# A change to a kernel

A Trainium2 kernel in raw Bass. Each change is traced through the code before it is run; then its result is given, and at the end why.

## The inputs

From the reference program:

~~~python
D_MODEL = 2048
BATCH = 1
SEQ = 256
DEPTH = 1
N_MIXERS = 4
HEAD_DIM = 128
N_HEADS = D_MODEL // HEAD_DIM
Q_BLOCK = 128
EPS = 1e-6
FOX_FGATE_BIAS = 2.0
MLA_Q_RANK = 512
MLA_KV_RANK = 512
MLA_NOPE = 128
MLA_ROPE = 64
MLA_V = 128
ROPE_THETA = 10000.0
SGU_CHUNK = 128
SGU_WIDTH = D_MODEL
SGU_GROUP_DIM = 128
SGU_GROUPS = SGU_WIDTH // SGU_GROUP_DIM
D_FF = 5632
CONV_WIDTH = 3
CHUNK = 64
HG_HEADS = 8
HG_DK = 128
HG_DV = 128
HG_WIDTH = HG_HEADS * HG_DV
AT_HEADS = 16
AT_DH = 64
AT_WIDTH = AT_HEADS * AT_DH
LEFT_CHUNKS = 8
BAND = (LEFT_CHUNKS + 1) * CHUNK
REL_CLIP = 256
N_REL = 2 * REL_CLIP + 1
D_FF_2 = 4 * D_MODEL
N_BRANCH = 2
D_IN = 4 * HG_WIDTH + 3 * AT_WIDTH + N_BRANCH * D_MODEL
SPLIT_POINTS = (HG_WIDTH, 2 * HG_WIDTH, 3 * HG_WIDTH, 4 * HG_WIDTH,
                4 * HG_WIDTH + AT_WIDTH, 4 * HG_WIDTH + 2 * AT_WIDTH, 4 * HG_WIDTH + 3 * AT_WIDTH)
_drawn_inputs = setup_inputs
def setup_inputs(seed=0):
    out = dict(first_inputs(seed))
    for name, value in second_inputs(seed + 1).items():
        if name != "x":
            out[name + "_2"] = value
    return out
def setup_inputs(seed=0):
    import zlib
    import numpy as np
    out = dict(_drawn_inputs(seed))
    spreads = {}
    factors = {'ffn_conv_b': 7.111,
     'hg_norm_w_2': 25.502,
     'rel_bias_2': 24.554,
     'norm_mix_w_2': 6.469,
     'norm_mlp_w_2': 16.437,
     'norm_final_w_2': 7.393}
    for name, (base, spread) in spreads.items():
        noise = np.random.default_rng([zlib.crc32(name.encode()), seed]).standard_normal(out[name].shape)
        drawn = base * np.exp(spread * noise) if base else spread * noise
        out[name] = __import__('jax').numpy.asarray(drawn.astype(out[name].dtype))
    for name, factor in factors.items():
        out[name] = (out[name] * factor).astype(out[name].dtype)
    return out
~~~

## The kernel

This version passes the check below. Parts that the changes do not touch are left out, as marked.

~~~python
from contextlib import ExitStack
import numpy as np
import concourse.bass as bass
from concourse import mybir
ALU = mybir.AluOpType
ACT = mybir.ActivationFunctionType
AX_X = mybir.AxisListType.X
F32 = mybir.dt.float32
F32R = mybir.dt.float32r
U8 = mybir.dt.uint8
P = 128
T = 256
TT = T // P
D = 2048
KT = D // P
EPS = 1e-6
BIG = 1e30
CW = 512
JT = CW // P
RING = 4
AHEAD = RING - 1
SLOT_K = 2
SPC = KT // SLOT_K
NCH = D // CW
FOX_H = 16
GROUPS = FOX_H // JT
D_FF = 5632
FFN1 = D_FF // CW
HG_H = 8
HG_W = HG_H * P
AT_H = 16
AT_D = 64
AT_W = AT_H * AT_D
REL = 256
LEVELS = 8
D_FF_2 = 4 * D
FFN2 = D_FF_2 // CW
C_ID, C_CAUSAL, C_BAND, C_END = 0, 128, 384, 640
# ... lines 39 to 56 left out
    def __init__(self, eng, sem):
        self.eng, self.sem, self.base, self.n = eng, sem, 0, 0
    def link(self, ins):
        ins.then_inc(self.sem, 1)
        self.n += 1
        self.eng.wait_ge(self.sem, self.base + self.n)
    def enter(self, i, first, per):
        self.start, self.per = self.n, per
        self.base, self.n = (i - first) * per + self.start, 0
    def leave(self, passes):
        assert self.n == self.per, (self.n, self.per)
        self.base, self.n = 0, self.start + passes * self.per
def build_program(nc, a, out):
    with ExitStack() as ctx:
        def sb(name, shape, dt=F32):
            return ctx.enter_context(nc.sbuf_tensor(name, shape, dt))
        def sem(name):
            return ctx.enter_context(nc.semaphore(name))
# ... lines 75 to 77 left out
        A_hi, A_lo = sb("A_hi", [P, KT, T], F32R), sb("A_lo", [P, KT, T], F32R)
        B_hi, B_lo = sb("B_hi", [P, KT, T], F32R), sb("B_lo", [P, KT, T], F32R)
        C_hi, C_lo = sb("C_hi", [P, JT, T], F32R), sb("C_lo", [P, JT, T], F32R)
# ... lines 81 to 90 left out
        ident = const[:, C_ID:C_ID + P]
        def unit(k):
            return scratch[:, k, :]
        rstd = small[:, 0:2]
# ... lines 95 to 106 left out
        f_bias = small[:, 98:114]
        mean_t = small[:, 130:138]
        wait_slot = small[:, 143:144]
        acc = ctx.enter_context(nc.psum_tensor("acc", [P, 8, CW], F32))
        BK = [(0, 1), (2, 3), (4, 5), (6, 7)]
        D1_BANKS = [BK[0], BK[1], BK[0], BK[3]]
        D2_BANKS, D2_LAST = [BK[1], BK[3], BK[0], BK[1]], [BK[0], BK[3], BK[1], BK[0]]
        turn_ps = acc[:, 4:6, :].rearrange("p b c -> p (b c)")
        pair3 = acc[:, 6:8, :].rearrange("p b c -> p (b c)")
        landed = [sem(f"landed{i}") for i in range(RING)]
        w_hi_ready, w_lo_ready, slot_done = sem("w_hi_ready"), sem("w_lo_ready"), sem("slot_done")
        x_in = [sem(f"x_in{c}") for c in range(NCH)]
        ident_in, const_in, tab_in, f_kept = sem("ident_in"), sem("const_in"), sem("tab_in"), sem("f_kept")
        f_in, late_in, level_in, gain_in = sem("f_in"), sem("late_in"), sem("level_in"), sem("gain_in")
        bias_in = [sem("bias_in0"), sem("bias_in1")]
        lb_shift, lb_exp, f_z = sem("lb_shift"), sem("lb_exp"), sem("f_z")
        product, gated_hi, squared, merge_read = sem("product"), sem("gated_hi"), sem("squared"), sem("merge_read")
        hg_gated = sem("hg_gated")
        out_sent, hg_gain_in, levels_made = sem("out_sent"), sem("hg_gain_in"), sem("levels_made")
        tabs_turned, tabs_kept, f_turned = sem("tabs_turned"), sem("tabs_kept"), sem("f_turned")
        f_hi, f_lo = sem("f_hi"), sem("f_lo")
        z1_half, z1_first = sem("z1_half"), sem("z1_first")
        turned, turn_act, turn_dve = sem("turned"), sem("turn_act"), sem("turn_dve")
        squares, sums, rstd_ready = sem("squares"), sem("sums"), sem("rstd_ready")
        z1_out, res1_out, up1_out, down1_out = sem("z1_out"), sem("res1_out"), sem("up1_out"), sem("down1_out")
        z2_out, merged_out, res2_out = sem("z2_out"), sem("merged_out"), sem("res2_out")
        up2_out, down2_out = sem("up2_out"), sem("down2_out")
        head_sums, head_rstd, head_normed = sem("head_sums"), sem("head_rstd"), sem("head_normed")
        f_log, log_f, cum_turned, cum_kept = (
            sem("f_log"), sem("log_f"), sem("cum_turned"), sem("cum_kept"))
        qk_turned, qk_kept = sem("qk_turned"), sem("qk_kept")
        cum_out, gate_in, bias_made = sem("cum_out"), [sem(f"gate_in{g}") for g in range(GROUPS)], sem("bias_made")
        scored, masked, exped, probs = sem("scored"), sem("masked"), sem("exped"), sem("probs")
        probs_turned, probs_kept, mixed = sem("probs_turned"), sem("probs_kept"), sem("mixed")
# ... lines 141 to 150 left out
        def rounds(slots):
            assert slots % RING == 0
            return slots // RING
# ... lines 154 to 161 left out
        R7 = R6 + rounds(NCH * SPC)
        B7 = rounds(SPC + NCH * JT // SLOT_K)
        R_END = R7 + FFN2 * B7
        F1 = rounds(3 * SPC)
        U1 = rounds(2 * SPC)
        U2 = rounds(SPC)
        TN_X, TN_RES1, TN_FFN1, TN_DOWN1 = 0, 4, 8, 8 + 2 * FFN1
        TN_HG = TN_DOWN1 + 4
        TN_MERGE, TN_RES2, TN_FFN2 = TN_HG + 6, TN_HG + 10, TN_HG + 14
# ... lines 171 to 173 left out
        GATE_COL = [4 * HG_W + 3 * AT_W + k * CW for k in range(8)]
# ... lines 175 to 177 left out
        HG_AT = [18, 54]
        AT_AT = [92, 132]
# ... lines 180 to 192 left out
        def at_steps(p):
            steps = []
            for g, b in enumerate(AT_AT):
                for j in range(8):
                    for kind, at in (("mix", 2 * j + 5), ("turn_p", 2 * j + 3), ("score", 2 * j + 1)):
                        if p == b + at:
                            steps.append((kind, g, j))
                for j in range(0, 8, 2):
                    if p == b + 2 * j - 1:
                        steps.append(("turn_qk", g, j))
            return steps
        def fox_steps(p, last=False):
            at = {"mix": 5, "turn_p": 3, "score": 1, "turn_qk": 0} if last else \
                 {"mix": 8, "turn_p": 5, "score": 3, "turn_qk": 1}
            return [(kind, j) for kind in ("mix", "turn_p", "score", "turn_qk") for j in range(JT)
                    if p == 2 * j + at[kind]]
        stage_q, stage_k = unit(0), unit(1)
# ... lines 210 to 220 left out
        cum_rows = nc.dram_tensor("cum_rows", (FOX_H, 3, P), F32, kind="Internal").ap()
# ... lines 222 to 227 left out
        q2T, k2T = unit(6)[:, 0:T], unit(6)[:, T:3 * T].rearrange("p (u t) -> p u t", u=2)
        h_q, h_k, run, rest = unit(4), unit(5), unit(6), unit(7)
        h_v, h_g = unit(8), unit(9)
        Z = [unit(10), unit(11)]
        near, far = unit(12), unit(13)[:, 0:CW]
        GATE_U = [8, 9, 10, 11, 12, 13, 14, 4]
        gain_out = scratch[:, 4:6, :].rearrange("p u c -> p (u c)")
        @block.sync
        def _(sp):
            x = a["x"].rearrange("b (t p) d -> p (b t) d", p=P)
            def load(R, p, w, row, col, wait=True):
                ring = p % RING
                if wait:
                    sp.wait_ge(w_lo_ready, RING * R + p - AHEAD)
                src = w[row:row + SLOT_K * P, bass.ds(col, CW)].rearrange("(k p) n -> p k n", p=P)
                sp.dma_start(raw[:, ring, :].rearrange("p (k n) -> p k n", k=SLOT_K), src).then_inc(landed[ring], 16)
            def fox_body(R, g, first=False):
                for k in range(3):
                    for s in range(SPC):
                        p = k * SPC + s
                        if first and p < NCH:
                            c = slice(p * CW, (p + 1) * CW)
                            sp.dma_start(resid[:, :, c], x[:, :, c]).then_inc(x_in[p], 16)
                        load(R, p, a["w1"], s * SLOT_K * P, g * CW + k * D, wait=not (first and p < RING))
            fox_body(R1, 0, first=True)
            with sp.Fori(1, GROUPS) as g:
                fox_body(R1 + F1 * g, g)
            for p, (c, k) in enumerate(OUT1):
                load(R2, p, a["wo1"], k * SLOT_K * P, c * CW)
            def ups1(R, i):
                for k in range(2):
                    for s in range(SPC):
                        load(R, k * SPC + s, a["up1"], s * SLOT_K * P, i * CW + k * D_FF)
            def downs(R, p0, w, i):
                for n in range(NCH):
                    for s in range(JT // SLOT_K):
                        rows = w[bass.ds(i * CW + s * SLOT_K * P, SLOT_K * P), n * CW:(n + 1) * CW]
                        p = p0 + n * (JT // SLOT_K) + s
                        sp.wait_ge(w_lo_ready, RING * R + p - AHEAD)
                        sp.dma_start(raw[:, p % RING, :].rearrange("p (k n) -> p k n", k=SLOT_K),
                                     rows.rearrange("(k p) n -> p k n", p=P)).then_inc(landed[p % RING], 16)
            ups1(R3, 0)
            with sp.Fori(1, FFN1) as i:
                R = R3 + U1 + B3 * (i - 1)
# ... lines 272 to 278 left out
                for s in range(SPC):
                    w, r = (a["wa"], s) if s < SPC // 2 else (a["wb"], s - SPC // 2)
                    load(R5, n * SPC + s, w, r * SLOT_K * P, n * CW)
            for n in range(NCH):
                for s in range(SPC):
                    load(R6, n * SPC + s, a["wo2"], s * SLOT_K * P, n * CW)
            def ups2(R, i):
                for s in range(SPC):
                    load(R, s, a["up2"], s * SLOT_K * P, i * CW)
            ups2(R7, 0)
            with sp.Fori(1, FFN2) as i:
                R = R7 + U2 + B7 * (i - 1)
                ups2(R, i)
                downs(R, SPC, a["down2"], i - 1)
            downs(R_END - 2, 0, a["down2"], FFN2 - 1)
            o = out.rearrange("b (t p) d -> p (b t) d", p=P)
            for k in range(2 * TT):
                t, v = k % 2, slice(k // 2 * D // 2, (k // 2 + 1) * D // 2)
                sp.wait_ge(final_ready[t], k // 2 + 1)
                sp.dma_start(o[:, t, v], resid[:, t, v]).then_inc(out_sent, 16)
            sp.wait_ge(out_sent, 2 * TT * 16)
        @block.tensor
        def _(pe):
            def gemm(R, p, hi, lo, kp, banks, first, last, late=None, half=None):
                pe.wait_ge(w_lo_ready, RING * R + p + 1)
                ring = p % RING
                for t in range(TT):
                    if late and t == 1:
                        pe.wait_ge(*late)
                    for kk in range(SLOT_K):
                        kt = kp * SLOT_K + kk
                        wh, wl = (w[:, ring, kk * CW:(kk + 1) * CW] for w in (w_hi, w_lo))
                        o, ts = acc[:, banks[t], :], slice(t * P, (t + 1) * P)
                        pe.matmul(o, hi[:, kt, ts], wh, start=first and kk == 0, stop=False)
                        pe.matmul(o, hi[:, kt, ts], wl, start=False, stop=False)
                        m = pe.matmul(o, lo[:, kt, ts], wh, start=False, stop=last and kk == SLOT_K - 1)
                    if half and t == 0:
                        m.then_inc(half, 1)
                m.then_inc(slot_done, 1)
            def turn(src, n):
                pe.wait_ge(turn_act, n)
                pe.wait_ge(turn_dve, n)
                for j in range(JT):
                    for t in range(TT):
                        m = pe.transpose(turn_ps[:, j * T + t * P:j * T + (t + 1) * P], src(t, j), ident)
                m.then_inc(turned, 1)
            def halves(u):
                return lambda t, j: u[:, t * CW + j * P:t * CW + (j + 1) * P]
            def chunk_of_resid(c):
                return lambda t, j: resid[:, t, c * CW + j * P:c * CW + (j + 1) * P]
# ... lines 329 to 361 left out
            def cumulate():
                pe.wait_ge(log_f, 1)
                pe.wait_ge(late_in, 16)
                pe.matmul(acc[0:FOX_H, 7, 0:T], logf[:, 0, :], until, start=True, stop=False)
                pe.matmul(acc[0:FOX_H, 7, P:T], logf[:, 1, :], until[:, 0:P], start=False, stop=True).then_inc(cum_turned, 1)
            def scores(n, q, k):
                pe.wait_ge(masked, n)
                for t in range(TT):
                    o = acc[:, 6, t * P:t * P + (t + 1) * P]
                    m = pe.matmul(o, q[:, t * P:(t + 1) * P], k[:, 0:(t + 1) * P], start=True, stop=True)
                m.then_inc(scored, 1)
            def turn_probs(n, buf):
                pe.wait_ge(probs, n + 1)
                pe.wait_ge(probs_kept, n)
                for c in range(3):
                    m = pe.transpose(acc[:, 7, c * P:(c + 1) * P], prob[:, buf, c * P:(c + 1) * P], ident)
                m.then_inc(probs_turned, 1)
# ... lines 379 to 457 left out
            def downs(R, p0, banks, free, ready, steps=None, operand=(C_hi, C_lo)):
                for q in range(2 * NCH):
                    n, s = divmod(q, 2)
                    if steps:
                        steps(q)
                    if q == 0:
                        pe.wait_ge(*ready)
                    if s == 0 and free[n]:
                        pe.wait_ge(*free[n])
                    gemm(R, p0 + q, *operand, s, banks[n], s == 0, s == 1)
            ups1(R3, 0, first=True)
            def pass1(R, i, steps=None):
                ups1(R, i)
                downs(R, 2 * SPC, D1_BANKS, [(up1_out, 2 * i + 1), (up1_out, 2 * i + 2), (down1_out, 4 * i - 3), None],
                      (gated, i), steps)
                pe.wait_ge(down1_out, 4 * i - 1)
            def last_turn1(q):
                if q == 2:
                    pe.wait_ge(up1_out, 2 * FFN1)
                    turn(halves(stage_q), TN_FFN1 + 2 * FFN1 - 1)
            def down1_steps(q):
                if q >= 3 and q % 2 == 1:
                    m = (q - 3) // 2
                    pe.wait_ge(down1_out, 4 * (FFN1 - 1) + m + 1)
                    turn(chunk_of_resid(m), TN_DOWN1 + m)
# ... lines 483 to 509 left out
            def hg_mix(g):
                pe.wait_ge(lv_kept, (LEVELS + 1) * (g + 1))
                pe.wait_ge(z2_out, 4 * g + 3)
                v = halves(h_v)
                for j in range(JT):
                    pe.matmul(pair3[:, j * P:(j + 1) * P], near[:, 2 * j * P:(2 * j + 1) * P], v(0, j),
                              start=True, stop=True)
                for j in range(JT):
                    o = pair3[:, CW + j * P:CW + (j + 1) * P]
                    pe.matmul(o, far[:, j * P:(j + 1) * P], v(0, j), start=True, stop=False)
                    m = pe.matmul(o, near[:, (2 * j + 1) * P:(2 * j + 2) * P], v(1, j), start=False, stop=True)
                m.then_inc(hg_mixed, 1)
# ... lines 522 to 552 left out
            for p in range(Z2 * SPC):
# ... lines 554 to 573 left out
                if p == 0:
                    pe.wait_ge(down1_out, 4 * FFN1 - 1)
                    pe.wait_ge(turn_dve, TN_DOWN1 + 3)
                if p == 6:
                    pe.wait_ge(turn_dve, TN_DOWN1 + 4)
                if s == 0 and c >= 2:
                    pe.wait_ge(z2_out, c - 1)
                gemm(R4, p, A_hi, A_lo, s, BK[c % 2], s == 0, s == SPC - 1)
            H = SPC // 2
            for p in range(NCH * SPC):
# ... lines 584 to 587 left out
                if p == 0:
                    pe.wait_ge(z2_out, Z2 - 1)
                    pe.wait_ge(turn_dve, TN_HG + 6)
                if p == H:
                    pe.wait_ge(z2_out, Z2)
                    pe.wait_ge(mixed_lo, FOX_H + AT_H // 2)
                if s % H == 0 and n:
                    pe.wait_ge(merge_read, 2 * n - 1 + s // H)
                gemm(R5, p, B_hi, B_lo, s, BK[s // H], s % H == 0, s % H == H - 1)
            for p in range(NCH * SPC):
# ... lines 598 to 604 left out
                if p == 0:
                    pe.wait_ge(turn_dve, TN_MERGE + 3)
                if p == 6:
                    pe.wait_ge(turn_dve, TN_MERGE + 4)
                if s == 0:
                    if n < 2:
                        pe.wait_ge(merge_read, 2 * NCH - 1 + n)
                    else:
                        pe.wait_ge(res2_out, n - 1)
                gemm(R6, p, A_hi, A_lo, s, BK[n % 2], s == 0, s == SPC - 1)
            def ups2(R, i, first=False):
                for p in range(SPC):
                    if first:
                        if p == 0:
                            pe.wait_ge(res2_out, 3)
                            pe.wait_ge(turn_dve, TN_RES2 + 3)
                        if p == 2:
                            pe.wait_ge(res2_out, 4)
                            turn(chunk_of_resid(3), TN_RES2 + 3)
                        if p == 6:
                            pe.wait_ge(turn_dve, TN_RES2 + 4)
                    elif p == 2:
                        pe.wait_ge(squared, i)
                        turn(halves(stage_q), TN_FFN2 + i - 1)
                    gemm(R, p, B_hi, B_lo, p, BK[3 if first else 0], p == 0, p == SPC - 1)
            ups2(R7, 0, first=True)
            def pass2(R, i, ready, steps=None):
                ups2(R, i)
                downs(R, SPC, D2_BANKS, [None, None, (up2_out, i + 1), (down2_out, 4 * i - 3)],
                      ready, steps)
                pe.wait_ge(down2_out, 4 * i - 1)
            def last_turn2(q):
                if q == 3:
                    pe.wait_ge(squared, FFN2)
                    turn(halves(stage_q), TN_FFN2 + FFN2 - 1)
            with pe.Fori(1, FFN2 - 1) as i:
                pass2(R7 + U2 + B7 * (i - 1), i, (turn_dve, TN_FFN2 + i))
            pass2(R_END - 2 - B7, FFN2 - 1, (turn_dve, TN_FFN2 + FFN2 - 1), last_turn2)
            ND2 = 4 * (FFN2 - 1)
            downs(R_END - 2, 0, D2_LAST, [None, None, (down2_out, ND2), (down2_out, ND2 + 1)],
                  (turn_dve, TN_FFN2 + FFN2), None, (A_hi, A_lo))
        @block.scalar
        def _(act):
            chain = Chain(act, act_self)
            def split(R, p):
                q = p + AHEAD
                act.wait_ge(landed[q % RING], 16 * (R + q // RING + 1))
                if not (isinstance(R, int) and R + q // RING == 0):
                    act.wait_ge(slot_done, RING * R + p)
                act.activation(w_hi[:, q % RING, :], raw[:, q % RING, :], ACT.Copy).then_inc(w_hi_ready, 1)
            def evacuate(dst, banks, scale, after, done, func=ACT.Copy, half=None, first=None):
                for t in range(TT):
                    if half and t == 0:
                        act.wait_ge(*half)
                    elif not half and t == 0 or half and t == 1:
                        act.wait_ge(slot_done, after)
                    m = act.activation(dst[:, t * CW:(t + 1) * CW], acc[:, banks[t], :], func, scale=scale[:, t:t + 1])
                    if first and t == 0:
                        m.then_inc(first, 1)
                m.then_inc(done, 1)
            def square(k, c):
                act.wait_ge(squares, NCH * k + c)
                for t in range(TT):
                    m = act.activation(junk[:, :], resid[:, t, c * CW:(c + 1) * CW], ACT.Square, scale=D ** -0.5,
                                       accum_out=ssq[:, t * NCH + c:t * NCH + c + 1])
                    if t < TT - 1:
                        chain.link(m)
                m.then_inc(squares, 1)
            def operand(n, hi, kt, g=None):
                act.wait_ge(turned, n + 1)
                if g is None:
                    m = act.activation(hi[:, kt:kt + JT, :].rearrange("p k t -> p (k t)"), turn_ps, ACT.Copy)
                else:
                    for j in range(JT):
                        m = act.activation(hi[:, kt + j, :], turn_ps[:, j * T:(j + 1) * T], ACT.Copy,
                                           scale=gain[:, g + kt + j:g + kt + j + 1])
                m.then_inc(turn_act, 1)
            def softmax(n, buf):
                act.wait_ge(masked, n + 1)
                for t in range(TT):
                    v = prob[:, buf, t * P:t * P + (t + 1) * P]
                    m = act.activation(v, v, ACT.Exp, scale=-1.0, bias=least[:, 2 * buf + t:2 * buf + t + 1],
                                       accum_out=psums[:, 2 * buf + t:2 * buf + t + 1])
                m.then_inc(exped, 1)
            def keep_probs(n):
                act.wait_ge(probs_turned, n + 1)
                act.wait_ge(mixed, n)
                act.activation(pT[:, :], acc[:, 7, 0:3 * P], ACT.Copy).then_inc(probs_kept, 1)
            def keep_mix(n, nth, dst):
                act.wait_ge(mixed, n + 1)
                act.activation(dst, acc[:, 5, 0:T].unsqueeze(1), ACT.Copy).then_inc(mixed_hi, 1)
# ... lines 696 to 792 left out
            def conv_tap(i, half, dst, n):
                act.wait_ge(turned, n + 1)
                for j in range(JT):
                    col = JT * i + j + half * (D_FF // P)
                    m = act.activation(dst[:, j * T:(j + 1) * T], turn_ps[:, j * T:(j + 1) * T], ACT.Identity,
                                       scale=conv[:, 2, bass.ds(col, 1)], bias=conv[:, 3, bass.ds(col, 1)])
                m.then_inc(turn_act, 1)
            def conv_value(i):
                conv_tap(i, 1, u_T, TN_FFN1 + 2 * i + 1)
            def gated_value(i, hi=C_hi):
                act.wait_ge(product, i + 1)
                act.activation(hi[:, 0:JT, :].rearrange("p k t -> p (k t)"), u_T, ACT.Copy).then_inc(gated_hi, 1)
# ... lines 805 to 827 left out
            with act.Fori(1, FFN1 - 1) as i:
                R = R3 + U1 + B3 * (i - 1)
# ... lines 830 to 905 left out
            for p in range(Z2 * SPC):
# ... lines 907 to 912 left out
                if step:
                    g, kind, k = step
                    if kind in ("turn_q", "turn_f"):
                        f = kind == "turn_f"
                        act.wait_ge(turned, TN_HG + 3 * g + f + 1)
                        act.wait_ge(turn_dve, TN_HG + 3 * g + f)
                        if g:
                            act.wait_ge(hg_gated, g)
                            act.wait_ge(hg_sums, g)
                        act.activation(unit(14), turn_ps, ACT.Sigmoid).then_inc(turn_act, 1)
                    if kind == "mix":
                        act.wait_ge(hg_mixed, g + 1)
                        act.wait_ge(hg_gated, g + 1)
                        act.activation(unit(14), pair3, ACT.Square, scale=P ** -0.5).then_inc(hg_square, 1)
                    if kind == "turn_y":
                        operand(TN_HG + 3 * g + 2, B_hi, g * JT)
# ... lines 929 to 945 left out
                n, s = divmod(p, SPC)
                if p == 2:
                    operand(TN_MERGE + NCH - 1, A_hi, (NCH - 1) * JT)
                if p == 2 + SPC * n and n:
                    operand(TN_RES2 + n - 1, B_hi, (n - 1) * JT, G_MLP2)
                    square(3, n - 1)
            def ups2(R, i, first=False):
                for p in range(SPC):
                    split(R, p)
                    if first and p == 2:
                        operand(TN_RES2 + 3, B_hi, 3 * JT, G_MLP2)
                        square(3, 3)
                        act.wait_ge(rstd_ready, 4)
                    if not first and p == 2:
                        act.wait_ge(slot_done, RING * R)
                        operand(TN_FFN2 + i - 1, C_hi, 0)
                if not first:
                    act.wait_ge(turned, TN_FFN2 + i)
                evacuate(stage_q, BK[3 if first else 0], rstd, RING * R + SPC, up2_out, ACT.Relu)
            ups2(R7, 0, first=True)
            with act.Fori(1, FFN2 - 1) as i:
                R = R7 + U2 + B7 * (i - 1)
                ups2(R, i)
                for q in range(2 * NCH):
                    split(R, SPC + q)
            ups2(R_END - 2 - B7, FFN2 - 1)
            for q in range(2 * NCH):
                split(R_END - 4, q)
                if q == 3:
                    operand(TN_FFN2 + FFN2 - 1, A_hi, 0)
            for q in range(2 * NCH):
                if q + AHEAD < 2 * NCH:
                    split(R_END - 2, q)
                if q % 2 == 1:
                    act.wait_ge(down2_out, 4 * (FFN2 - 1) + q // 2 + 1)
                    square(4, q // 2)
            act.wait_ge(rstd_ready, 5)
            act.wait_ge(gained, NCH)
            for k in range(2):
                v = resid[:, 1, k * D // 2:(k + 1) * D // 2]
                act.activation(v, v, ACT.Copy, scale=rstd[:, 1:2]).then_inc(final_ready[1], 1)
        @block.vector
        def _(dve):
            chain = Chain(dve, dve_self)
            f32 = lambda ap: ap.bitcast(F32)
            def split(R, p):
                q = p + AHEAD
                dve.wait_ge(w_hi_ready, RING * R + q + 1)
                dve.tensor_tensor(w_lo[:, q % RING, :], raw[:, q % RING, :], f32(w_hi[:, q % RING, :]),
                                  ALU.subtract).then_inc(w_lo_ready, 1)
            def operand(n, hi, lo, kt, g=None):
                dve.wait_ge(turn_act, n + 1)
                if g is None:
                    m = dve.tensor_tensor(flat(lo[:, kt:kt + JT, :]), turn_ps, f32(flat(hi[:, kt:kt + JT, :])), ALU.subtract)
                else:
                    for j in range(JT):
                        m = dve.scalar_tensor_tensor(
                            out=lo[:, kt + j, :], in0=turn_ps[:, j * T:(j + 1) * T],
                            scalar=gain[:, g + kt + j:g + kt + j + 1], in1=f32(hi[:, kt + j, :]),
                            op0=ALU.mult, op1=ALU.subtract)
                m.then_inc(turn_dve, 1)
            def flat(v):
                return v.rearrange("p k t -> p (k t)")
            def sum_squares(k):
                dve.wait_ge(squares, NCH * (k + 1))
                dve.tensor_reduce(ssum, ssq.rearrange("p (t c) -> p t c", t=TT), AX_X, ALU.add).then_inc(sums, 1)
            def add_chunk(c, banks, after, done):
                dve.wait_ge(slot_done, after)
                v = resid[:, :, c * CW:(c + 1) * CW]
                dve.tensor_tensor(v, v, acc[:, banks[0]:banks[1] + 1, :], ALU.add).then_inc(done, 1)
            def heads_of(u):
                return u.rearrange("p (h d) -> p h d", d=P)
# ... lines 1018 to 1033 left out
            def keep_mix(nth, hi, lo):
                dve.wait_ge(mixed_hi, nth + 1)
                dve.tensor_tensor(lo, acc[:, 5, 0:T].unsqueeze(1), f32(hi), ALU.subtract).then_inc(mixed_lo, 1)
# ... lines 1037 to 1080 left out
            def head_squares(u, nth):
                dve.wait_ge(z1_out, nth)
                chain.link(dve.scalar_tensor_tensor(out=sq_sb, in0=u, scalar=1.0 / P, in1=u,
                                                    op0=ALU.mult, op1=ALU.mult))
                dve.tensor_reduce(head_ss, heads_of(sq_sb), AX_X, ALU.add).then_inc(head_sums, 1)
            def head_norm(u, nth):
                dve.wait_ge(head_rstd, nth)
                dve.tensor_tensor(heads_of(u), heads_of(u), head_rs.unsqueeze(2).to_broadcast([P, 2 * JT, P]),
                                  ALU.mult).then_inc(head_normed, 1)
            def mask_gates(g):
                dve.wait_ge(gate_in[g], 16)
                v = gates[:, g * JT:(g + 1) * JT, 0:3:2, :]
                mask = const[:, C_CAUSAL + P:C_CAUSAL + 2 * P].unsqueeze(1).unsqueeze(1).to_broadcast([P, JT, 2, P])
                chain.link(dve.tensor_tensor(v, v, mask, ALU.add))
            def fox_step(kind, g, j):
                n = JT * g + j
                if kind == "score":
                    mask_scores(n, j % 2, lambda t: gates[:, n, t:2 * t + 1, :].rearrange("p b c -> p (b c)"))
                if kind == "mix":
                    keep_mix(n, B_hi[:, bass.ds(n, 1), :], B_lo[:, bass.ds(n, 1), :])
# ... lines 1101 to 1135 left out
            def conv_taps(i, half, dst, n):
                dve.wait_ge(turn_act, n + 1)
                for d in (1, 2):
                    for j in range(JT):
                        col = JT * i + j + half * (D_FF // P)
                        v = dst[:, j * T + d:(j + 1) * T]
                        m = dve.scalar_tensor_tensor(out=v, in0=turn_ps[:, j * T:(j + 1) * T - d],
                                                     scalar=conv[:, 2 - d, bass.ds(col, 1)], in1=v,
                                                     op0=ALU.mult, op1=ALU.add)
                    if d == 1:
                        chain.link(m)
                m.then_inc(turn_dve, 1)
            def value_steps(step, i, hi=C_hi, lo=C_lo):
                if step == 0:
                    conv_taps(i, 1, u_T, TN_FFN1 + 2 * i + 1)
                if step == 1:
                    gated_product(i)
                if step == 2:
                    dve.wait_ge(gated_hi, i + 1)
                    dve.tensor_tensor(flat(lo[:, 0:JT, :]), u_T, f32(flat(hi[:, 0:JT, :])), ALU.subtract).then_inc(gated, 1)
            def gated_product(i):
                dve.wait_ge(turn_dve, TN_FFN1 + 2 * i + 2)
                dve.tensor_tensor(u_T, u_T, g_T, ALU.mult).then_inc(product, 1)
            def ups1(R, i, first=False):
                for p in range(2 * SPC):
                    split(R, p)
                    if first and p == 2:
                        operand(TN_RES1 + 3, A_hi, A_lo, 3 * JT, G_FFN)
                        sum_squares(1)
                    if not first and 1 <= p <= 3:
                        value_steps(p - 1, i - 1)
                    if p == 10:
                        conv_taps(i, 0, g_T, TN_FFN1 + 2 * i)
                        dve.wait_ge(gate_sig, i + 1)
                        chain.link(dve.tensor_tensor(g_T, g_T, s_T, ALU.mult))
            def downs(R, p0, banks, done, ahead=True, steps=None):
                for q in range(2 * NCH):
                    if ahead or q + AHEAD < 2 * NCH:
                        split(R, p0 + q)
                    if steps:
                        steps(q)
                    if q % 2 == 1:
                        add_chunk(q // 2, banks[q // 2], RING * R + p0 + q + 1, done)
            ups1(R3, 0, first=True)
            with dve.Fori(1, FFN1 - 1) as i:
                chain.enter(i, 1, 3)
                R = R3 + U1 + B3 * (i - 1)
# ... lines 1183 to 1187 left out
            def down1_steps(q):
                if q >= 3 and q % 2 == 1:
                    m = (q - 3) // 2
                    operand(TN_DOWN1 + m, A_hi, A_lo, m * JT, G_MIX2)
            downs(R4 - 2, 0, D1_BANKS, down1_out, steps=down1_steps)
            def blocks_of(u, h):
                return u.rearrange("p (b u h) -> p b u h", u=2, h=h)
# ... lines 1195 to 1221 left out
            for p in range(Z2 * SPC):
# ... lines 1223 to 1257 left out
                for g, b in enumerate(HG_AT):
                    if p == b + 32:
                        dve.wait_ge(hg_rstd, g + 1)
                        dve.wait_ge(hg_gated, g + 1)
                        chain.link(dve.tensor_tensor(heads_of(Z[0]), heads_of(pair3),
                                                     head_rs.unsqueeze(2).to_broadcast([P, 2 * JT, P]), ALU.mult))
                        dve.tensor_tensor(Z[0], Z[0], h_g, ALU.mult).then_inc(hg_normed, 1)
                    if p == b + 34:
                        operand(TN_HG + 3 * g + 2, B_hi, B_lo, g * JT)
                    if p == 4 * SPC * (g + 1):
                        dve.wait_ge(hg_sig, g + 1)
                        chain.link(dve.tensor_tensor(h_g, h_g, unit(14), ALU.mult))
                        dve.tensor_tensor(heads_of(h_g), heads_of(h_g),
                                          hg_gain[:, :].unsqueeze(1).to_broadcast([P, 2 * JT, P]),
                                          ALU.mult).then_inc(hg_gated, 1)
                for g, at in enumerate((AT_AT[0] - 1, AT_AT[0] + 24)):
                    if p == at:
# ... lines 1275 to 1285 left out
            H = SPC // 2
            for p in range(NCH * SPC):
# ... lines 1288 to 1291 left out
                if s % H == H - 1:
                    k = s // H
                    dve.wait_ge(gate2_sig, n + 1)
                    dve.wait_ge(slot_done, RING * R5 + p + 1)
                    if k == 0 and n:
                        dve.wait_ge(turned, TN_MERGE + n)
                    g3 = unit(GATE_U[n + NCH * k]).rearrange("p (t c) -> p t c", t=TT)
                    dve.tensor_tensor((stage_q, stage_k)[k].rearrange("p (t c) -> p t c", t=TT), g3,
                                      acc[:, 2 * k:2 * k + 2, :], ALU.mult).then_inc(merge_read, 1)
                    if k == 1:
                        dve.wait_ge(merge_read, 2 * n + 2)
                        dve.tensor_tensor(stage_q, stage_q, stage_k, ALU.add).then_inc(merged_out, 1)
            for p in range(NCH * SPC):
                split(R6, p)
                n, s = divmod(p, SPC)
                if p == 2:
                    operand(TN_MERGE + NCH - 1, A_hi, A_lo, (NCH - 1) * JT)
                if p == 2 + SPC * n and n:
                    operand(TN_RES2 + n - 1, B_hi, B_lo, (n - 1) * JT, G_MLP2)
                if s == SPC - 1:
                    add_chunk(n, BK[n % 2], RING * R6 + p + 1, res2_out)
            def ups2(R, i, first=False):
                for p in range(SPC):
                    split(R, p)
                    if first and p == 2:
                        operand(TN_RES2 + 3, B_hi, B_lo, 3 * JT, G_MLP2)
                        sum_squares(3)
                    if not first and p == 2:
                        operand(TN_FFN2 + i - 1, C_hi, C_lo, 0)
                dve.wait_ge(up2_out, i + 1)
                dve.tensor_tensor(stage_q, stage_q, stage_q, ALU.mult).then_inc(squared, 1)
            ups2(R7, 0, first=True)
            with dve.Fori(1, FFN2 - 1) as i:
                R = R7 + U2 + B7 * (i - 1)
                ups2(R, i)
                downs(R, SPC, D2_BANKS, down2_out)
            ups2(R_END - 2 - B7, FFN2 - 1)
            downs(R_END - 4, 0, D2_BANKS, down2_out,
                  steps=lambda q: q == 3 and operand(TN_FFN2 + FFN2 - 1, A_hi, A_lo, 0))
            def gain_chunk(c):
                dve.wait_ge(squares, NCH * 4 + c + 1)
                v = slice(c * CW, (c + 1) * CW)
                dve.tensor_tensor(resid[:, :, v], resid[:, :, v], gain_out[:, v].unsqueeze(1).to_broadcast([P, TT, CW]),
                                  ALU.mult).then_inc(gained, 1)
            dve.wait_ge(gain_in, 16)
            downs(R_END - 2, 0, D2_LAST, down2_out, ahead=False,
                  steps=lambda q: q in (3, 5) and gain_chunk(q // 2 - 1))
            gain_chunk(NCH - 2)
            sum_squares(4)
            gain_chunk(NCH - 1)
            dve.wait_ge(rstd_ready, 5)
            dve.wait_ge(gained, NCH)
            for k in range(2):
                v = resid[:, 0, k * D // 2:(k + 1) * D // 2]
                dve.tensor_scalar(v, v, rstd[:, 0:1], None, ALU.mult).then_inc(final_ready[0], 1)
        @block.gpsimd
        def _(pool):
            chain = Chain(pool, pool_self)
            pool.memset(nothalf, -0.5).then_inc(filled, 1)
            pool.memset(eps, EPS).then_inc(filled, 1)
            pool.memset(junk[:, :], 0.0).then_inc(filled, 1)
            pool.wait_ge(filled, 3)
            def inverse_root(out_, mean, width, done):
                chain.link(pool.tensor_tensor(mean_t[:, 0:width], mean, eps[:, 0:width], ALU.add))
                pool.tensor_tensor(out_, mean_t[:, 0:width], nothalf[:, 0:width], ALU.pow).then_inc(done, 1)
            def norm(k):
                pool.wait_ge(sums, k + 1)
                inverse_root(rstd, ssum, TT, rstd_ready)
            def head_norms(g):
                for k in range(2):
                    pool.wait_ge(head_sums, 2 * g + k + 1)
                    if not (isinstance(g, int) and g == 0 and k == 0):
                        pool.wait_ge(head_normed, 2 * g + k)
                    inverse_root(head_rs, head_ss, 2 * JT, head_rstd)
            norm(0)
            head_norms(0)
            pool.wait_ge(level_in, 16)
            pool.tensor_copy(levels[:, :, :].rearrange("p l t -> p (l t)"), level_rows).then_inc(levels_made, 1)
            for g in range(1, GROUPS):
                head_norms(g)
            norm(1)
            pool.wait_ge(masked, FOX_H)
            pool.memset(near, 0.0).then_inc(filled, 1)
            pool.wait_ge(gated, FFN1)
            pool.memset(scratch[:, 2:4, :], 0.0).then_inc(zeroed, 1)
            norm(2)
            def load_bias(g):
                rel = a["rel"]
                src = bass.AP(tensor=rel.tensor, offset=rel[8 * g:8 * g + 1, REL - P + 1:REL - P + 2].offset,
                              ap=[[1, P], [2 * REL + 1, 8], [1, T]])
                pool.dma_start(rel_rows, src).then_inc(bias_in[g], 16)
            for g in range(2):
                pool.wait_ge(hg_sums, g + 1)
                inverse_root(head_rs, head_ss, 2 * JT, hg_rstd)
                if g == 0:
                    pool.wait_ge(hg_normed, 1)
            pool.wait_ge(lv_ready, 2 * (LEVELS + 1))
            pool.wait_ge(lv_done, 2 * (LEVELS + 1))
            pool.memset(unit(6)[:, T:3 * T], 0.0).then_inc(zeroed, 1)
            pool.wait_ge(hg_mixed, 2)
            load_bias(0)
            pool.wait_ge(bias_made, 1)
            load_bias(1)
            norm(3)
            pool.wait_ge(merged_out, NCH)
            pool.dma_start(gain_out, a["gain_out"].partition_broadcast(P)).then_inc(gain_in, 16)
            norm(4)
def kernel(**inputs):
    import concourse.bacc as bacc
    from concourse.bass_utils import run_bass_kernel_spmd
    def row_tiles(name, rows):
        return np.asarray(inputs[name]).reshape(rows, P)
# ... lines 1404 to 1415 left out
        "rows": np.concatenate([gains, taps, row_tiles("ffn_conv_b", 88)]),
# ... lines 1417 to 1420 left out
    for name, v in arrays.items():
        v = np.ascontiguousarray(v)
        fed[f"in_{name}"] = v
        aps[name] = nc.dram_tensor(f"in_{name}", v.shape, mybir.dt.from_np(v.dtype), kind="ExternalInput").ap()
    out = nc.dram_tensor("out_h", (1, T, D), F32, kind="ExternalOutput").ap()
# ... lines 1426 to 1429 left out
~~~

## The check

Each version is built for the chip and then run in the instruction-level simulator with its race detector on. The run must end, and the outputs must be finite and agree with the reference within bounds. A version can fail by a data race, a semaphore race, a deadlock, NaN or inf, wrong values, a read of memory that it has not written, or a refusal by the build. The simulator fills memory that was never written with NaN and refuses most reads of bytes that still belong to an earlier tile. The race detector takes semaphore waits and drains, with what follows from them, as order. Queue order serves between TensorE's matmuls and transposes, except in the row-tile case below; on another engine it does not order a compute instruction's write after an earlier compute instruction's read, whatever the distance. It also counts as data races, when nothing orders them, two engines on one PSUM bank and 32-partition quadrant, reads included; two matmuls from different row tiles of one tiling mode into one bank and quadrant; and two Pool instructions in which different Q7 cores both read or both write the same 16 partitions, the cores being counted from each operand's start partition. A wait on an engine's compute instruction covers its earlier compute instructions. Most reads of SBUF or PSUM bytes last written under another tensor's name are refused, padding included.

## Change 1, to the kernel above

~~~diff
--- before.py
+++ after.py
@@ -110,7 +110,7 @@
         acc = ctx.enter_context(nc.psum_tensor("acc", [P, 8, CW], F32))
         BK = [(0, 1), (2, 3), (4, 5), (6, 7)]
         D1_BANKS = [BK[0], BK[1], BK[0], BK[3]]
-        D2_BANKS, D2_LAST = [BK[1], BK[3], BK[0], BK[1]], [BK[0], BK[3], BK[1], BK[0]]
+        D2_BANKS = [BK[1], BK[2], BK[3], BK[1]]
         turn_ps = acc[:, 4:6, :].rearrange("p b c -> p (b c)")
         pair3 = acc[:, 6:8, :].rearrange("p b c -> p (b c)")
         landed = [sem(f"landed{i}") for i in range(RING)]
@@ -120,7 +120,7 @@
         f_in, late_in, level_in, gain_in = sem("f_in"), sem("late_in"), sem("level_in"), sem("gain_in")
         bias_in = [sem("bias_in0"), sem("bias_in1")]
         lb_shift, lb_exp, f_z = sem("lb_shift"), sem("lb_exp"), sem("f_z")
-        product, gated_hi, squared, merge_read = sem("product"), sem("gated_hi"), sem("squared"), sem("merge_read")
+        product, gated_hi, merge_read = sem("product"), sem("gated_hi"), sem("merge_read")
         hg_gated = sem("hg_gated")
         out_sent, hg_gain_in, levels_made = sem("out_sent"), sem("hg_gain_in"), sem("levels_made")
         tabs_turned, tabs_kept, f_turned = sem("tabs_turned"), sem("tabs_kept"), sem("f_turned")
@@ -131,6 +131,9 @@
         z1_out, res1_out, up1_out, down1_out = sem("z1_out"), sem("res1_out"), sem("up1_out"), sem("down1_out")
         z2_out, merged_out, res2_out = sem("z2_out"), sem("merged_out"), sem("res2_out")
         up2_out, down2_out = sem("up2_out"), sem("down2_out")
+        up2_squared, up2_block, up2_sent, up2_back = (
+            sem("up2_squared"), sem("up2_block"), sem("up2_sent"), sem("up2_back"))
+        up2_hi, up2_lo = sem("up2_hi"), sem("up2_lo")
         head_sums, head_rstd, head_normed = sem("head_sums"), sem("head_rstd"), sem("head_normed")
         f_log, log_f, cum_turned, cum_kept = (
             sem("f_log"), sem("log_f"), sem("cum_turned"), sem("cum_kept"))
@@ -231,7 +234,15 @@
         Z = [unit(10), unit(11)]
         near, far = unit(12), unit(13)[:, 0:CW]
         GATE_U = [8, 9, 10, 11, 12, 13, 14, 4]
+        block_q, block_x, block_t = unit(0), unit(2), unit(3)
+        turn_rows = nc.dram_tensor("turn_rows", (P, 1024), F32, kind="Internal").ap()
         gain_out = scratch[:, 4:6, :].rearrange("p u c -> p (u c)")
+        def by_block(u, t):
+            return u.rearrange("p (b j t q) -> p t j b q", b=4, j=JT, t=TT)[:, t]
+        def from_quads(u):
+            return u.rearrange("p (a m q) -> p m a q", a=4, m=JT * TT)
+        def in_tokens(v):
+            return v.rearrange("p k (t a q) -> p (k t) a q", t=TT, a=4)
         @block.sync
         def _(sp):
             x = a["x"].rearrange("b (t p) d -> p (b t) d", p=P)
@@ -258,9 +269,11 @@
                 for k in range(2):
                     for s in range(SPC):
                         load(R, k * SPC + s, a["up1"], s * SLOT_K * P, i * CW + k * D_FF)
-            def downs(R, p0, w, i):
+            def downs(R, p0, w, i, steps={}):
                 for n in range(NCH):
                     for s in range(JT // SLOT_K):
+                        if n * (JT // SLOT_K) + s in steps:
+                            steps[n * (JT // SLOT_K) + s]()
                         rows = w[bass.ds(i * CW + s * SLOT_K * P, SLOT_K * P), n * CW:(n + 1) * CW]
                         p = p0 + n * (JT // SLOT_K) + s
                         sp.wait_ge(w_lo_ready, RING * R + p - AHEAD)
@@ -282,15 +295,34 @@
             for n in range(NCH):
                 for s in range(SPC):
                     load(R6, n * SPC + s, a["wo2"], s * SLOT_K * P, n * CW)
-            def ups2(R, i):
+            def turn2_out(i):
+                sp.wait_ge(up2_block, i + 1)
+                if not (isinstance(i, int) and i == 0):
+                    sp.wait_ge(up2_back, 64 * i)
+                sp.dma_start(turn_rows, block_x).then_inc(up2_sent, 16)
+            def turn2_back(i):
+                sp.wait_ge(up2_sent, 16 * (i + 1))
+                if not (isinstance(i, int) and i == 0):
+                    sp.wait_ge(up2_lo, i)
+                rows = turn_rows.rearrange("(a p) (b e) -> b p a e", a=4, b=4)
+                for b in range(4):
+                    sp.dma_start(block_t[32 * b:32 * (b + 1), :].rearrange("p (a e) -> p a e", a=4),
+                                 rows[b]).then_inc(up2_back, 16)
+            def ups2(R, i, turn=None):
                 for s in range(SPC):
+                    if turn is not None and s == 1:
+                        turn2_out(turn)
+                    if turn is not None and s == 3:
+                        turn2_back(turn)
                     load(R, s, a["up2"], s * SLOT_K * P, i * CW)
             ups2(R7, 0)
-            with sp.Fori(1, FFN2) as i:
+            ups2(R7 + U2, 1, 0)
+            downs(R7 + U2, SPC, a["down2"], 0)
+            with sp.Fori(2, FFN2) as i:
                 R = R7 + U2 + B7 * (i - 1)
-                ups2(R, i)
+                ups2(R, i, i - 1)
                 downs(R, SPC, a["down2"], i - 1)
-            downs(R_END - 2, 0, a["down2"], FFN2 - 1)
+            downs(R_END - 2, 0, a["down2"], FFN2 - 1, steps={0: lambda: turn2_out(FFN2 - 1), 2: lambda: turn2_back(FFN2 - 1)})
             o = out.rearrange("b (t p) d -> p (b t) d", p=P)
             for k in range(2 * TT):
                 t, v = k % 2, slice(k // 2 * D // 2, (k // 2 + 1) * D // 2)
@@ -623,26 +655,18 @@
                             turn(chunk_of_resid(3), TN_RES2 + 3)
                         if p == 6:
                             pe.wait_ge(turn_dve, TN_RES2 + 4)
-                    elif p == 2:
-                        pe.wait_ge(squared, i)
-                        turn(halves(stage_q), TN_FFN2 + i - 1)
-                    gemm(R, p, B_hi, B_lo, p, BK[3 if first else 0], p == 0, p == SPC - 1)
+                    elif p == 0:
+                        pe.wait_ge(up2_out, i)
+                    gemm(R, p, B_hi, B_lo, p, BK[0], p == 0, p == SPC - 1)
             ups2(R7, 0, first=True)
-            def pass2(R, i, ready, steps=None):
+            def downs2(R, p0, i, operand):
+                downs(R, p0, D2_BANKS, [None, None, None, (down2_out, 4 * i - 3)], (up2_lo, i), None, operand)
+            with pe.Fori(1, FFN2) as i:
+                R = R7 + U2 + B7 * (i - 1)
                 ups2(R, i)
-                downs(R, SPC, D2_BANKS, [None, None, (up2_out, i + 1), (down2_out, 4 * i - 3)],
-                      ready, steps)
+                downs2(R, SPC, i, (C_hi, C_lo))
                 pe.wait_ge(down2_out, 4 * i - 1)
-            def last_turn2(q):
-                if q == 3:
-                    pe.wait_ge(squared, FFN2)
-                    turn(halves(stage_q), TN_FFN2 + FFN2 - 1)
-            with pe.Fori(1, FFN2 - 1) as i:
-                pass2(R7 + U2 + B7 * (i - 1), i, (turn_dve, TN_FFN2 + i))
-            pass2(R_END - 2 - B7, FFN2 - 1, (turn_dve, TN_FFN2 + FFN2 - 1), last_turn2)
-            ND2 = 4 * (FFN2 - 1)
-            downs(R_END - 2, 0, D2_LAST, [None, None, (down2_out, ND2), (down2_out, ND2 + 1)],
-                  (turn_dve, TN_FFN2 + FFN2), None, (A_hi, A_lo))
+            downs2(R_END - 2, 0, FFN2, (A_hi, A_lo))
         @block.scalar
         def _(act):
             chain = Chain(act, act_self)
@@ -949,6 +973,9 @@
                 if p == 2 + SPC * n and n:
                     operand(TN_RES2 + n - 1, B_hi, (n - 1) * JT, G_MLP2)
                     square(3, n - 1)
+            def up2_operand(i, hi):
+                act.wait_ge(up2_back, 64 * (i + 1))
+                act.activation(in_tokens(hi[:, 0:JT, :]), from_quads(block_t), ACT.Copy).then_inc(up2_hi, 1)
             def ups2(R, i, first=False):
                 for p in range(SPC):
                     split(R, p)
@@ -958,10 +985,14 @@
                         act.wait_ge(rstd_ready, 4)
                     if not first and p == 2:
                         act.wait_ge(slot_done, RING * R)
-                        operand(TN_FFN2 + i - 1, C_hi, 0)
+                        up2_operand(i - 1, C_hi)
                 if not first:
-                    act.wait_ge(turned, TN_FFN2 + i)
-                evacuate(stage_q, BK[3 if first else 0], rstd, RING * R + SPC, up2_out, ACT.Relu)
+                    act.wait_ge(up2_block, i)
+                act.wait_ge(slot_done, RING * R + SPC)
+                for t in range(TT):
+                    m = act.activation(by_block(block_q, t), acc[:, BK[0][t], :].rearrange("p (j b q) -> p j b q", j=JT, b=4),
+                                       ACT.Relu, scale=rstd[:, t:t + 1])
+                m.then_inc(up2_out, 1)
             ups2(R7, 0, first=True)
             with act.Fori(1, FFN2 - 1) as i:
                 R = R7 + U2 + B7 * (i - 1)
@@ -971,8 +1002,8 @@
             ups2(R_END - 2 - B7, FFN2 - 1)
             for q in range(2 * NCH):
                 split(R_END - 4, q)
-                if q == 3:
-                    operand(TN_FFN2 + FFN2 - 1, A_hi, 0)
+                if q == 5:
+                    up2_operand(FFN2 - 1, A_hi)
             for q in range(2 * NCH):
                 if q + AHEAD < 2 * NCH:
                     split(R_END - 2, q)
@@ -1310,6 +1341,10 @@
                     operand(TN_RES2 + n - 1, B_hi, B_lo, (n - 1) * JT, G_MLP2)
                 if s == SPC - 1:
                     add_chunk(n, BK[n % 2], RING * R6 + p + 1, res2_out)
+            def up2_operand(i, hi, lo):
+                dve.wait_ge(up2_hi, i + 1)
+                dve.tensor_tensor(in_tokens(lo[:, 0:JT, :]), from_quads(block_t), f32(in_tokens(hi[:, 0:JT, :])),
+                                  ALU.subtract).then_inc(up2_lo, 1)
             def ups2(R, i, first=False):
                 for p in range(SPC):
                     split(R, p)
@@ -1317,9 +1352,13 @@
                         operand(TN_RES2 + 3, B_hi, B_lo, 3 * JT, G_MLP2)
                         sum_squares(3)
                     if not first and p == 2:
-                        operand(TN_FFN2 + i - 1, C_hi, C_lo, 0)
+                        up2_operand(i - 1, C_hi, C_lo)
                 dve.wait_ge(up2_out, i + 1)
-                dve.tensor_tensor(stage_q, stage_q, stage_q, ALU.mult).then_inc(squared, 1)
+                dve.tensor_tensor(block_q, block_q, block_q, ALU.mult).then_inc(up2_squared, 1)
+                dve.wait_ge(up2_squared, i + 1)
+                if not first:
+                    dve.wait_ge(up2_sent, 16 * i)
+                dve.transpose(block_x, block_q).then_inc(up2_block, 1)
             ups2(R7, 0, first=True)
             with dve.Fori(1, FFN2 - 1) as i:
                 R = R7 + U2 + B7 * (i - 1)
@@ -1327,14 +1366,14 @@
                 downs(R, SPC, D2_BANKS, down2_out)
             ups2(R_END - 2 - B7, FFN2 - 1)
             downs(R_END - 4, 0, D2_BANKS, down2_out,
-                  steps=lambda q: q == 3 and operand(TN_FFN2 + FFN2 - 1, A_hi, A_lo, 0))
+                  steps=lambda q: q == 5 and up2_operand(FFN2 - 1, A_hi, A_lo))
             def gain_chunk(c):
                 dve.wait_ge(squares, NCH * 4 + c + 1)
                 v = slice(c * CW, (c + 1) * CW)
                 dve.tensor_tensor(resid[:, :, v], resid[:, :, v], gain_out[:, v].unsqueeze(1).to_broadcast([P, TT, CW]),
                                   ALU.mult).then_inc(gained, 1)
             dve.wait_ge(gain_in, 16)
-            downs(R_END - 2, 0, D2_LAST, down2_out, ahead=False,
+            downs(R_END - 2, 0, D2_BANKS, down2_out, ahead=False,
                   steps=lambda q: q in (3, 5) and gain_chunk(q // 2 - 1))
             gain_chunk(NCH - 2)
             sum_squares(4)
~~~

### Trace

1. The diff, hunk by hunk.
 - D2_BANKS becomes [BK[1], BK[2], BK[3], BK[1]] and D2_LAST goes, so banks 4-5 join the down accumulators.
 - Semaphore squared goes; up2_squared, up2_block, up2_sent, up2_back, up2_hi and up2_lo arrive.
 - block_q, block_x, block_t name units 0, 2, 3 of scratch; turn_rows is a (128, 1024) fp32 DRAM tensor; three view helpers are added.
 - Sync: downs takes steps; turn2_out and turn2_back are added, called at s == 1 and s == 3 of ups2 and at q 0 and 2 of the last downs; i = 1 is peeled off the loop.
 - TensorE: the turn in ups2 becomes a wait on up2_out, all ups use BK[0], and downs wait on up2_lo.
 - ScalarE: up2_operand reads block_t; the Relu evacuation writes block_q in block order; the last operand moves from q 3 to q 5.
 - VectorE: up2_operand is new; the tail of ups2 squares, then transposes 32x32 blocks into block_x.

2. Constants: SPC = 8, NCH = 4, JT = 4, FFN2 = 16, U2 = 2, B7 = rounds(16) = 4. Slots are counted from 4*R7. ups2(R7, 0) takes 0..7, iteration 1 takes 8..23 (ups 8..15, downs 16..23), and iteration 2 starts at 24. The last downs are 248..255, matching R_END - 2 = R7 + 62.

3. Is the new layout right? by_block puts y[t*128 + p, j*128 + b*32 + q] at block_q[p, (b j t q)], with 4*4*2*32 = 1024. The Trainium skill's VectorE page says the DVE transpose works in independent 32x32 blocks, so block_x[32a + q, (b, j, t), r] = y[t*128 + 32a + r, j*128 + 32b + q]. The read back "(a p) (b e) -> b p a e" puts row 32a + p, columns b*256 + e, at block_t[32b + p, a, e], e = (j t r). from_quads gives [p, (j t), a, r] and in_tokens gives the same order on the operand, where k stride 256 and t stride 128 merge. The feature lands on partition 32b + p and the token at t*128 + 32a + r, so the values are right.

4. Are the new operands legal? ScalarE reads PSUM fp32 and writes SBUF with three free dims. The square and transpose are SBUF to SBUF. The DMAs touch SBUF and DRAM only; each return DMA starts at partition 32b through dim 0, and its later dims step inside the row. Nothing is refused on these lines.

5. Are banks 0-1 free for the first ups? Their last reader is add_chunk(2, BK[0]) of R6, which gives res2_out 3, and `pe.wait_ge(res2_out, 3)` stands at p == 0. Banks 4-5 are last used by the turn of TN_RES2 + 3, read by ScalarE and VectorE; `pe.wait_ge(turn_dve, TN_RES2 + 4)` covers both at p == 6. That closes before any downs write there.

6. Does sync's new wait sit where its producer can reach it? First trip: `ups2(R7, 0)` loads slots 0..7. Next is `ups2(R7 + U2, 1, 0)`, with turn = 0, which is not None. At s = 0 slot 8 is loaded after w_lo_ready 4*R7 + 5. At s = 1, before load of slot 9, turn2_out(0) issues `sp.wait_ge(up2_block, 1)`. So slot 9 is not requested until VectorE has made the first block.

7. What must VectorE do before up2_block reaches 1? The increment is on `dve.transpose(block_x, block_q)` at the end of ups2(R7, 0), after `for p in range(SPC): split(R, p)`. split uses q = p + AHEAD, so p = 0..7 touches slots 3..10. At p = 6, q = 9, `dve.wait_ge(w_hi_ready, RING * R + q + 1)` needs 4*R7 + 10, hence ScalarE's conversion of slot 9.

8. Can ScalarE supply it? Its split(R7, 6) has q = 9: `act.wait_ge(landed[q % RING], 16 * (R + q // RING + 1))` is landed[1] >= 16*(R7 + 3). Slots 1, 5 and 9 of this stretch bring landed[1] to 16*(R7+1), 16*(R7+2), 16*(R7+3). Only slot 9's load meets the wait, and that load stands behind turn2_out(0) on sync. No other queue loads raw.

9. Could the Relu go around this? ScalarE's evacuation and up2_out follow the same eight splits, so it is behind split(R7, 6) too. TensorE can finish gemms 0..7, since gemm 7 needs only w_lo_ready 4*R7 + 8; it then reaches iteration 1 and waits for up2_out 1. The cycle is closed: sync waits for VectorE's transpose, VectorE for ScalarE's w_hi of slot 9, ScalarE for sync's load of slot 9. It depends on no timing.

10. Does a middle trip have it as well? For i = 2, slot 24 needs w_lo_ready 4*R7 + 21, so slot 20 has been split. VectorE splits slot 20 in downs of iteration 1, after its up2_block 2 (the tail comes after slot 18). The wait for up2_block 2 before slot 25 is therefore already met. The last call, turn2_out(15), stands before slot 248, and the tail of ups2 for i = 15 needs only slots to 242. Only the first trip lacks the eight down slots between ups and the next ups.

11. Remaining orders. The overwrite of turn_rows waits up2_back 64*i, the full count of four DMAs per trip; block_t's reload waits up2_lo, which follows up2_hi; block_x's rewrite waits up2_sent 16*i; block_q's rewrite by ScalarE waits up2_block i. The square-to-transpose dependency has `dve.wait_ge(up2_squared, i + 1)`. All of these hold. Earlier users of units 2 and 3 are partly in omitted lines, which are not guessed at.

12. Weighing: the printed lines show no refusal by the build and no race before the second FFN. The run should stop at the first turn of the second FFN, on every schedule, with sync, ScalarE and VectorE in a ring of waits. The forecast is a deadlock.

Verdict before the run: it deadlocks (chance of passing: 3 in 100).

### Result

The version deadlocked.

~~~text
DeadlockException: Deadlock detected!
simulate(): machine quiescent with 11 timeline(s) still parked — deadlock:
  Core 0: ACT waits for SP, SP waits for DVE, DVE waits for ACT.
  The program has branches, so an instruction said to be still to come may never run.
  Core 0: ACT is stuck at I-10951 (EventSemaphore, just before kernel.py:678): landed1 (Sem101) is 2560 and must be >= 2576. SP I-1123 (DMACopy, kernel.py:254) would add 16, but comes 1 instruction after I-1121, where SP is stuck; 9 more instructions would add to it.
  Core 0: SP is stuck at I-1121 (DMACopy, kernel.py:302): up2_block (Sem154) is 0 and must be >= 1. DVE I-13151 (StreamTranspose, kernel.py:1361) would add 1, but comes 3 instructions after I-13145, where DVE is stuck; 2 more instructions would add to it.
  Core 0: DVE is stuck at I-13145 (TensorTensor, kernel.py:1025): w_hi_ready (Sem104) is 641 and must be >= 642. ACT I-10952 (Activation, kernel.py:678) would add 1, but comes 1 instruction after I-10951, where ACT is stuck;
~~~

## Trying a fix

Steps 6 to 9 found this ring. SP I-1121 holds up2_block at 0 of 1, DVE I-13145 has w_hi_ready at 641 of 642, and ACT I-10951 has landed1 at 2560 of 2576, slot 9's load. The first block needs slots through 10. Separately, the last downs rewrite BK[1] unguarded.

~~~diff
--- before.py
+++ after.py
@@ -311,7 +311,7 @@
             def ups2(R, i, turn=None):
                 for s in range(SPC):
-                    if turn is not None and s == 1:
+                    if turn is not None and s == 3:
                         turn2_out(turn)
-                    if turn is not None and s == 3:
+                    if turn is not None and s == 5:
                         turn2_back(turn)
                     load(R, s, a["up2"], s * SLOT_K * P, i * CW)
@@ -661,5 +661,5 @@
             ups2(R7, 0, first=True)
             def downs2(R, p0, i, operand):
-                downs(R, p0, D2_BANKS, [None, None, None, (down2_out, 4 * i - 3)], (up2_lo, i), None, operand)
+                downs(R, p0, D2_BANKS, [(down2_out, 4 * i - 4), None, None, (down2_out, 4 * i - 3)], (up2_lo, i), None, operand)
             with pe.Fori(1, FFN2) as i:
                 R = R7 + U2 + B7 * (i - 1)
~~~

Slots 8 to 10 now load before the first wait for up2_block, and the return still precedes slot 13, before any load that needs the first operand. The hidden fault is at the end: up2_lo 16 is raised at q 5, before add_chunk 3 reads BK[1], so down2_out 60 now guards slot 248. That add does not wait for the last downs, so no new ring is seen. Left-out users of scratch units 2 and 3 remain the main risk. Chance of passing: 84 in 100.

The patched version passed the check.

The pass confirms that the ring is gone and bears out the layout and the left-out users of units 2 and 3. It does not test the BK[1] guard alone, and the patched version was not run on a chip. The patch cures both faults. Each turn in `ups2` is now issued two loads later, and the last downs wait for chunk 3 of pass 15. In earlier passes up2_lo already covers that guard.

## Why change 1 failed

The rule is in the code: each queue runs in order, and with AHEAD = 3 the end of one pass depends on loads of the next. A wait among the loads must stand after the last load that its producer needs. Before the change, sync's loads in the second FFN waited only for w_lo_ready, and the turn was TensorE's. By the code, the same waits would hang a chip on any timing (not run there).

The trace in hindsight. Steps 6 to 8 decided it. Step 8's "No other queue loads raw" rests partly on left-out lines; the message's ring of ACT, SP and DVE supports it.

The trace missed a second hazard, which no run has shown. The last downs of the failing version start in BK[1], which chunk 3 of pass 15 also uses. TensorE waits there for down2_out 4 * 15 - 1 = 59, up2_lo 16 and slot 248's w_lo_ready. VectorE raises all three by the end of q == 5, before `add_chunk` at q == 7 gives 60. The version before the change lacks the hazard: D2_LAST starts in BK[0], and BK[1] comes third, behind down2_out 60. The patched version keeps BK[1] first and waits for 60.

To carry over. When a wait is put into a load queue that prefetches ahead, compute the highest slot that the awaited producer must consume, including the lookahead, and check that its load comes before the wait. Do this separately for the first trip, where the slots between producer and wait may be missing.
